# A change to a kernel

A Trainium2 kernel in raw Bass. Each change is traced through the code before it is run; then its result is given, and at the end why.

## The inputs

From the reference program:

~~~python
D_MODEL = 1024
BATCH = 1
SEQ = 256
DEPTH = 1
N_META = 16
HEAD_DIM = 64
SWA_Q_HEADS = D_MODEL // (2 * HEAD_DIM)
SWA_KV_HEADS = max(SWA_Q_HEADS // 4, 1)
SWA_GROUP = SWA_Q_HEADS // SWA_KV_HEADS
FOX_HEADS = D_MODEL // (2 * HEAD_DIM)
SWA_Q_W = SWA_Q_HEADS * HEAD_DIM
SWA_KV_W = SWA_KV_HEADS * HEAD_DIM
FOX_W = FOX_HEADS * HEAD_DIM
D_MIX = SWA_Q_W + FOX_W
OFF_QA = SWA_Q_W
OFF_KA = OFF_QA + SWA_KV_W
OFF_VA = OFF_KA + SWA_KV_W
OFF_QB = OFF_VA + FOX_W
OFF_KB = OFF_QB + FOX_W
OFF_VB = OFF_KB + FOX_W
D_PROJ = OFF_VB + FOX_HEADS
WINDOW = 128
BLOCK = 128
N_BUCKETS = 32
MAX_DISTANCE = 128
D_FF = -(-8 * D_MODEL // (3 * 256)) * 256
EPS = 1e-6
NEG_INF = -1e30
ROPE_THETA = 10000.0
NEG_INF_2 = -1e30
SWA_HEADS = 8
SWA_KV_HEADS_2 = 2
SWA_GROUP_2 = SWA_HEADS // SWA_KV_HEADS_2
SWA_HEAD_DIM = 64
SWA_WINDOW = 128
SWA_BLOCK = 128
MLA_HEADS = 8
MLA_Q_RANK = 256
MLA_KV_RANK = 128
MLA_NOPE_DIM = 64
MLA_ROPE_DIM = 32
MLA_V_DIM = 64
MLA_Q_BLOCK = 128
N_MOD = 6
def setup_inputs(seed=0):
    out = dict(first_inputs(seed))
    for name, value in second_inputs(seed + 1).items():
        if name != "x":
            out[name + "_2"] = value
    return out
def setup_inputs(seed=0):
    import zlib
    import numpy as np
    out = dict(_drawn_inputs(seed))
    spreads = {}
    factors = {'sinks': 8.0,
     'b_ada_2': 4.651,
     'swa_sink_2': 8.0,
     'mla_q_norm_2': 8.0,
     'mla_kv_norm_2': 8.0,
     'out_norm_swa_2': 102.644,
     'out_norm_mla_2': 106.204,
     'final_norm_2': 20.724,
     'w_peer_query_2': 5.998,
     'peer_sub_keys_2': 6.145,
     'peer_expert_u_2': 6.957,
     'peer_expert_v_2': 6.133}
    for name, (base, spread) in spreads.items():
        noise = np.random.default_rng([zlib.crc32(name.encode()), seed]).standard_normal(out[name].shape)
        drawn = base * np.exp(spread * noise) if base else spread * noise
        out[name] = __import__('jax').numpy.asarray(drawn.astype(out[name].dtype))
    for name, factor in factors.items():
        out[name] = (out[name] * factor).astype(out[name].dtype)
    return out
~~~

## The kernel

This version passes the check below. Parts that the changes do not touch are left out, as marked.

~~~python
from contextlib import ExitStack
import numpy as np
import concourse.bass as bass
from concourse import mybir
F32 = mybir.dt.float32
F32R = mybir.dt.float32r
BF16 = mybir.dt.bfloat16
U32 = mybir.dt.uint32
ALU = mybir.AluOpType
ACT = mybir.ActivationFunctionType
AX_X = mybir.AxisListType.X
P = 128
D = 1024
DC = D // P
SEQ = 256
META = 16
N1 = SEQ + META
N2 = SEQ
HEADS = 8
DH = 64
FF = 2816
FC = FF // P
# ... lines 23 to 27 left out
MAX_DISTANCE = 128
NOPE = 64
ROPE = 32
QK = NOPE + ROPE
QR_C = 2
KEYS = 128
TOPK = 16
PAIRS = HEADS * TOPK
TILE_COLS = [(0, P), (P, P), (2 * P, META)]
# ... lines 37 to 42 stand in the diff
T_V1 = T_QK1 + N_QK1
T_OUT1 = T_V1 + N_V1
T_FFN = T_OUT1 + N_OUT
T_DOWN = T_FFN + N_FFN
T_QK2 = T_DOWN + N_DOWN
T_V2 = T_QK2 + N_QK2
T_OUT2 = T_V2 + N_V2
T_QUERY = T_OUT2 + N_OUT
# ... lines 51 to 54 left out
assert T_UP % RING == 0
WHOLE = [*range(T_V1, T_V1 + N_V1), *range(T_V2, T_V2 + N_V2), *range(T_SUB, T_SUB + N_SUB)]
def split_of(t):
    assert t not in WHOLE
# ... lines 59 to 70 left out
VEC = {}
_at = 0
for _name, _n in (("pre_mix", DC), ("post_mix", DC), ("pre_ffn", DC), ("post_ffn", DC), ("b_ada", 6 * DC),
                  ("q_norm", QR_C), ("kv_norm", 1), ("out_norm", DC), ("final", DC),
                  ("sinks1", HEADS), ("sinks2", HEADS)):
    VEC[_name] = (_at, _n)
    _at += _n
N_VEC = _at
SLOT_HEAD = [c + 4 * half for c in range(4) for half in range(2)]
# ... lines 80 to 101 left out
def shape_constants():
    out = np.zeros((P, N_CONST), np.float32)
    def put(name, a):
        at, n = CONST[name]
        assert a.shape[1] == n
        out[:a.shape[0], at:at + n] = a
# ... lines 108 to 151 left out
def build(nc, x_t, weights, w_ada, cond_row, up_experts, down_experts, small, vectors, w_f, b_f, rel, const, scratch, out):
    ctx = ExitStack()
    with ctx:
        base = -(-nc.sbuf_base // 32) * 32
        top = [0]
        def put(name, shape, at=None, dt=F32):
            cols = int(np.prod(shape[1:]))
            if at is None:
                at = top[0]
                top[0] += cols
            return nc.alloc_sbuf_tensor_at(name, shape, dt, offset=base + 4 * at, align_bytes=4).ap()
        ring = put("ring", [P, RING, D])
        ring_low = put("ring_low", [P, RING, D], 0, F32R)
        w_high = put("w_high", [P, HIGHS, D], dt=F32R)
# ... lines 166 to 169 left out
        vec = put("vec", [P, N_VEC])
        modv = put("modv", [P, 6 * DC])
# ... lines 172 to 182 left out
        assert base + 4 * top[0] <= nc.sbuf_usable_end
        end = top[0]
# ... lines 185 to 191 left out
        cond = put("cond", [P, D], top[0] - D)
        rstds = [put(f"rstd{i}", [P, N1]) for i in range(2)]
        rstd = rstds[0]
        small_sb = put("small_sb", [P, QR_C * HEADS * QK + HEADS * (NOPE + DH)])
        w_f_sb = put("w_f_sb", [P, DC, HEADS])
        bf_sb = put("bf_sb", [P, 1])
        rel_sb = put("rel_sb", [P, HEADS])
        cum_q = put("cum_q", [P, 3, HEADS])
# ... lines 200 to 206 stand in the diff
        v_nat = put("v_nat", [P, 3, N_V1 * P])
        score_at = top[0]
        probs_t = [put(f"probs_t{i}", [P, 3, 4 * P]) for i in range(2)]
        score = [put("score0", [P, 4, N1 + 2]), put("score1", [P, 4, N1 + 2]), put("score2", [P, 4, N1 + 2], squares_at)]
        normed1 = put("normed1", [P, DC, N1], score_at)
        rope_tmp2 = put("rope_tmp2", [P, DC, N2], score_at)
        mixed_at = top[0]
        mixed = put("mixed", [P, DC, N1])
        f_work = put("f_work", [P, 6, N1], mixed_at)
        bias_at = top[0]
        bias1 = put("bias1", [P, HEADS, N1])
        bias_vec = put("bias_vec", [P, N_BIAS], top[0])
        bias0, biasm = put("bias0", [P, HEADS, N1 - P]), put("biasm", [P, HEADS, META])
        fox1, fox0, foxm = put("fox1", [P, HEADS, N1]), put("fox0", [P, HEADS, N1 - P]), put("foxm", [P, HEADS, META])
        print("free", end - top[0], end-bias_at)
        assert top[0] <= end
# ... lines 223 to 232 stand in the diff
        query = put("query", [P, 16, N2])
        spare = put("spare", [P, 16, P], query_at)
        cand = put("cand", [P, HEADS, TOPK * TOPK], query_at + 16 * P)
        cand2 = put("cand2", [P, HEADS, TOPK * TOPK], query_at)
        top_v, top_i, top_if = (put(n, [P, 16, TOPK]) for n in ("top_v", "top_i", "top_if"))
        best_v, best_i, best_a, best_f = (put(n, [P, HEADS, TOPK]) for n in ("best_v", "best_i", "best_a", "best_f"))
        assert top[0] <= end
        last_keys = arena + (KEYS - RING) * N2
        late1, late2 = x_at + (DC + 4) * N1, x_at + 4 * N1
        hot1 = [put(f"hot1_{at}", [P, 2, GROUP, HALF], at, BF16) for at in (last_keys, late1)]
        gated1 = [put(f"gated1_{at}", [P, 2, 3, GROUP, HALF], at + GROUP * HALF, BF16) for at in (last_keys, late1)]
        hot2 = [put(f"hot2_{at}", [P, 2, GROUP, KEYS], at, BF16) for at in (last_keys + 4 * GROUP * HALF, late2)]
        zeros = put("zeros", [P, 512], late2 + GROUP * KEYS)
        assert GROUP * (4 * HALF + KEYS) <= RING * N2 and 4 * GROUP * HALF <= 4 * N1 and GROUP * KEYS + 512 <= 4 * N1
        psum = ctx.enter_context(nc.psum_tensor("psum", [P, 8, 512], F32))
# ... lines 248 to 254 stand in the diff
            cond_set ada_used mod_set
            scores_done scores_read max_set exp_done probs_set probs_turned probs_t_set
            attended mixed_set modulated resid_set silu_set ffn_act_set ffn_high_set ffn_low_set
            rot_done rope_set k_rope_set mla_up_done mla_up_set
            keys_scored keys_evacuated topk_set gate_exp_set gates_ready choice_turned choice_t_set
            gate_parts_set hot1_set hot2_set hot1_gated ones_restored gates_done gates_used gelu_set zeros_set
            picked_high_set picked_low_set final_set out_stored vector_step scalar_step
        """.split()
        s = {n: ctx.enter_context(nc.semaphore(n)) for n in names}
        x_landed = [ctx.enter_context(nc.semaphore(f"x_landed{i}")) for i in range(4)]
        landed = [ctx.enter_context(nc.semaphore(f"landed{i}")) for i in range(RING)]
        ada_landed = [ctx.enter_context(nc.semaphore(f"ada_landed{i}")) for i in range(2)]
        cond_landed = ctx.enter_context(nc.semaphore("cond_landed"))
        def vcol(name, j=0):
            at, n = VEC[name]
            assert j < n
            return vec[:, at + j:at + j + 1]
# ... lines 272 to 278 left out
        units1 = [(kind, g, qt) for kind in (0, 1) for g in (0, 1) for qt in (0, 1, 2)]
        units2 = [(kind, g, qt) for kind in (2, 3) for g in (0, 1) for qt in (0, 1)]
        units = units1 + units2
# ... lines 282 to 287 left out
        def key_blocks(u):
            kind, _, qt = units[u]
            k0 = shape_of(u)[0]
            last = 3 if kind < 2 else 2
            first = qt if kind < 2 else 0
            return [(t, TILE_COLS[t][0] - k0, TILE_COLS[t][1]) for t in range(first, last)]
# ... lines 294 to 300 left out
            return units[u][0] in (0, 2)
        block = ctx.enter_context(nc.Block())
        @block.sync
        def _(sp):
            for q in range(4):
                sp.dma_start(resid[:, 2 * q:2 * q + 2, :], x_t[:, 2 * q:2 * q + 2, :]).then_inc(x_landed[q], 16)
            for slot in range(RING):
                sp.dma_start(ring[:, slot, :], weights[slot]).then_inc(landed[slot], 16)
# ... lines 309 to 315 stand in the diff
                with sp.Fori(start, tiles // RING) as i:
                    for slot in range(RING):
                        sp.wait_ge(s["tile_used"], i * RING + (first - start * RING) + slot - RING + 1)
                        sp.dma_start(ring[:, slot, :], source[bass.ds(i * RING + slot, 1)].rearrange("a p n -> p (a n)")).then_inc(landed[slot], 16)
            for q in range(4):
                sp.wait_ge(s["final_set"], q + 1)
                sp.dma_start(out[:, 2 * q:2 * q + 2, :], lin_out[:, 2 * q:2 * q + 2, 0:N2]).then_inc(s["out_stored"], 16)
            sp.wait_ge(s["out_stored"], 4 * 16)
        @block.gpsimd
        def _(pool):
            nc.gpsimd.memset(ones[:, :], 1.0).then_inc(s["ones_set"], 1)
            nc.gpsimd.memset(eps[:, :], EPS).then_inc(s["ones_set"], 1)
# ... lines 328 to 334 stand in the diff
            def rows(section, nq, nk):
                at, _, _, u0 = section
                return bass.AP(scratch.tensor, scratch.offset + at - u0 - (nq - 1), [[1, nq], [N_BIAS, HEADS], [1, nk]])
            pool.dma_start(fox1[:, :, 0:P], rows(BIAS_OWN, P, P)).then_inc(s["bias_tables_landed"], 16)
            pool.dma_start(fox1[:, :, P:2 * P], rows(BIAS_PREV, P, P)).then_inc(s["bias_tables_landed"], 16)
            pool.dma_start(fox1[:, :, 2 * P:N1], rows(BIAS_META1, P, META)).then_inc(s["bias_tables_landed"], 16)
# ... lines 341 to 350 stand in the diff
                nc.gpsimd.tensor_tensor(ring_low[:, t % RING, :], ring[:, t % RING, :], w_high[:, n % HIGHS, :].bitcast(F32),
                                        ALU.subtract).then_inc(s["pool_low_set"], 1)
            def pool_lows(t, i=0):
                if by_pool(t + LEAD):
                    pool_low(t + LEAD, i)
            def gate_rows(n, g, b, place):
                shape = [P, 3, GROUP, HALF]
                gates = gate_parts[:, :, bass.ds(g * GROUP, GROUP)].unsqueeze(3).broadcast_to(shape)
                pool.wait_ge(s["hot1_set"], n + 1)
                nc.gpsimd.tensor_tensor(gated1[place][:, b], hot1[place][:, b].unsqueeze(1).broadcast_to(shape), gates,
                                        ALU.mult).then_inc(s["hot1_gated"], 1)
# ... lines 362 to 364 left out
            with pool.Fori(0, HALF // RING) as i:
# ... lines 366 to 368 left out
            with pool.Fori(0, HALF // RING - 1) as i:
# ... lines 370 to 378 left out
            with pool.Fori(0, HALF // RING) as i:
# ... lines 380 to 382 left out
            with pool.Fori(HALF // RING, KEYS // RING - 1) as i:
# ... lines 384 to 390 left out
        def _(act):
            steps = [0]
            def step(ins):
                steps[0] += 1
                ins.then_inc(s["scalar_step"], 1)
            def settle():
                act.wait_ge(s["scalar_step"], steps[0])
            act.dma_start(vec[:, :], vectors).then_inc(s["first_landed"], 16)
            act.dma_start(w_f_sb, w_f).then_inc(s["first_landed"], 16)
            act.dma_start(bf_sb[0:HEADS, :], b_f).then_inc(s["first_landed"], 16)
            act.dma_start(rel_sb[0:BUCKETS, :], rel).then_inc(s["first_landed"], 16)
            act.dma_start(consts[0:BUCKETS, FEW_ROWS - 2 * P:], const[0:BUCKETS, FEW_ROWS:]).then_inc(s["first_landed"], 16)
# ... lines 403 to 406 left out
            def factors(n, *sizes):
                for m, chunks in enumerate(sizes):
                    act.wait_ge(s["norm_summed"], norms[0] + m + 1)
                    step(nc.scalar.activation(rstds[m][:, 0:n], bank[7 - m][:, 0:n], ACT.Ln, bias=eps[:, 0:1], scale=1.0 / (chunks * P)))
                settle()
# ... lines 412 to 421 left out
            def high_to(t):
                while next_high[0] < t:
# ... lines 424 to 441 left out
            act.wait_ge(s["ones_set"], 2)
# ... lines 443 to 451 left out
            step(nc.scalar.activation(f_work[0:HEADS, 1, :], f_work[0:HEADS, 0, :], ACT.Abs))
            settle()
            step(nc.scalar.activation(f_work[0:HEADS, 2, :], f_work[0:HEADS, 1, :], ACT.Exp, scale=-1.0))
            settle()
            nc.scalar.activation(f_work[0:HEADS, 1, :], f_work[0:HEADS, 2, :], ACT.Ln, bias=ones[0:HEADS, 0:1]).then_inc(s["forget_exp"], 1)
            act.wait_ge(cond_landed, 16)
            nc.scalar.activation(cond[:, :], cond[:, :], ACT.Silu).then_inc(s["cond_set"], 1)
# ... lines 459 to 494 left out
            attention(0, len(units1))
            act.wait_ge(s["mixed_set"], len(units1))
            x_highs(mixed, N1, None)
            def take_outputs(r0, last_tile):
                for j in range(DC):
                    evacuate(r0 + j, last_tile(j), lin_out[:, j, :], bank[(r0 + j) % 4][:, 0:N1])
                    if j % 2:
                        act.wait_ge(s["proj_evacuated"], r0 + j + 1)
                        square(lin_out[:, j - 1:j + 1, :], j - 1, N1)
            def resid_squares(n, before):
                for q in range(4):
                    act.wait_ge(s["resid_set"], before + q + 1)
                    square(resid[:, 2 * q:2 * q + 2, 0:n], 2 * q, n)
            take_outputs(R_OUT1, lambda j: T_OUT1 + j)
            factors(N1, DC)
            resid_squares(N1, 0)
            factors(N1, DC)
            x_highs(normed, N1, 4)
            def loop_high(i, t):
                n = split_of(t)
                act.wait_ge(landed[t % RING], (i + t // RING + 1) * 16)
                act.wait_ge(s["tile_used"], i * RING + t - HIGHS + 1)
                nc.scalar.activation(w_high[:, n % HIGHS, :], ring[:, t % RING, :], ACT.Copy).then_inc(s["high_set"], 1)
            def silu(j, k):
                act.wait_ge(s["tile_used"], j * 2 + T_FFN + 2)
# ... lines 520 to 523 left out
            def silu_pair(i, k):
# ... lines 525 to 531 left out
                if not (unrolled and j == 0):
                    ffn_highs(j - 1, slice(j - 1, j) if unrolled else bass.ds(j - 1, 1), (k - 1) % 4)
            for k in range(4):
                silu_pair(0, k)
            with act.Fori(1, FC // 4) as i:
                for k in range(4):
                    silu_pair(i, k)
            for k in range(FC % 4):
                silu_pair(FC // 4, k)
            ffn_highs(FC - 1, slice(FC - 1, FC), (FC - 1) % 4)
            next_high[0] = T_DOWN + LEAD
            take_outputs(R_DOWN, lambda j: T_DOWN + (j * FC + FC - 1) // DC)
# ... lines 544 to 546 left out
            def add_shift(n, at):
                for q in range(5):
                    if q < 4:
                        for c in (2 * q, 2 * q + 1):
                            act.wait_ge(s["modulated"], n * DC + c + 1)
                            step(nc.scalar.activation(normed[:, c, 0:N2], normed[:, c, 0:N2], ACT.Identity,
                                                      bias=modv[:, at + c:at + c + 1]))
# ... lines 554 to 557 left out
            for j in range(N_QK2):
                r = R_QK2 + j
                evacuate(r, T_QK2 + j, qk[:, j, 0:N2], bank[r % 4][:, 0:N2], scale=0.125 if j < 4 else 1.0)
# ... lines 561 to 576 left out
            attention(len(units1), len(units))
            act.wait_ge(s["mixed_set"], len(units))
# ... lines 579 to 603 left out
            def gelus(first, last):
                with act.Fori(first, last) as i:
                    for k in range(RING):
                        loop_high(i, T_UP + k + LEAD)
                        e = i * RING + k
                        gelu(e, bass.ds(e, 1), k % 4)
# ... lines 610 to 623 left out
            def down_operands(first, last):
                with act.Fori(first, last) as i:
                    for k in range(RING):
                        loop_high(i, T_DOWN_E + k + LEAD)
                        picked_high(bass.ds(i * RING + k + LEAD, 1), (k + LEAD) % 4)
# ... lines 629 to 646 left out
        def _(pe):
# ... lines 648 to 690 left out
            pe.wait_ge(s["ones_set"], 1)
            sum_squares(N1)
            pe.wait_ge(s["first_landed"], 16 * 5)
            hot = cst("bucket", BUCKETS)
            nc.tensor.matmul(bank[4][0:HEADS, 0:512], rel_sb[0:BUCKETS, :], hot[:, 0:512], start=True, stop=True)
            nc.tensor.matmul(bank[5][0:HEADS, 0:N_BIAS - 512], rel_sb[0:BUCKETS, :], hot[:, 512:N_BIAS],
                             start=True, stop=True).then_inc(s["bias_summed"], 1)
            for c in range(DC):
                if c % 2 == 0:
                    pe.wait_ge(s["normed_set"], c // 2 + 1)
                ins = nc.tensor.matmul(bank[0][0:HEADS, 0:N1], w_f_sb[:, c, :], normed1[:, c, :], start=(c == 0), stop=(c == DC - 1))
# ... lines 702 to 708 stand in the diff
                    pe.wait_ge(s["bias_taken"], n - 3)
                nc.tensor.matmul(bank[4 + n % 4][0:rows, 0:cols], cst("flip")[0:rows, P - rows:P], src, start=True, stop=True).then_inc(s["bias_flipped"], 1)
            def spread(h):
                if h >= 2:
                    pe.wait_ge(s["fox_tables_set"], h - 1)
                sel = cst("select", HEADS).rearrange("p (h n) -> p h n", n=P)
                nc.tensor.matmul(bank[5 + h % 2][:, 0:N1], sel[:, h, :], f_work[0:HEADS, 5, :], start=True, stop=True).then_inc(s["cum_spread"], 1)
            natural(R_V1, T_V1, TILE_COLS, normed1)
# ... lines 717 to 728 left out
            def scores(u):
                kind, g, _ = units[u]
                k0, nk, q0, nq = shape_of(u)
                if u not in (0, len(units1)):
# ... lines 733 to 755 left out
            def attend(u):
# ... lines 757 to 759 left out
                if u > 0:
                    pe.wait_ge(s["mixed_set"], u)
# ... lines 762 to 780 left out
            attention(0, len(units1))
# ... lines 782 to 797 left out
            with pe.Fori(1, FC // 4) as i:
                for k in range(4):
                    gate_up(i, k)
            for k in range(FC % 4):
                gate_up(FC // 4, k)
            pe.wait_ge(s["ffn_low_set"], FC)
            for j in range(DC):
                b = bank_free(R_DOWN + j)
                for f in range(FC):
                    n = j * FC + f
# ... lines 808 to 810 left out
                    ins = nc.tensor.matmul(b[:, 0:N1], low, ffn_high[:, f, :], start=False, stop=(f == FC - 1))
# ... lines 812 to 817 left out
            for j in range(N_QK2):
                linear(R_QK2 + j, T_QK2 + j, N2, 3 if j == 0 else None)
            natural(R_V2, T_V2, TILE_COLS[0:2], normed)
            sum_pair(0, range(QR_C), N2)
            sum_pair(2, range(2, 3), N2, 6, 1)
            pe.wait_ge(s["proj_evacuated"], R_OUT2)
            for j in range(5):
                ins = nc.tensor.matmul(flat[:, j * N2:(j + 1) * N2], cst("rot64"), qk[:, j, 0:N2], start=True, stop=True)
            ins.then_inc(s["rot_done"], 1)
# ... lines 827 to 832 stand in the diff
                for c in range(QR_C):
                    ins = nc.tensor.matmul(flat[0:QK, h * N2:(h + 1) * N2], w_q[:, c, h * QK:(h + 1) * QK], normed[:, c, 0:N2],
                                           start=(c == 0), stop=(c == QR_C - 1))
            ins.then_inc(s["mla_up_done"], 1)
            pe.wait_ge(s["rope_set"], 2)
            pe.wait_ge(s["normed_set"], 10)
            for t in range(2):
                ins = nc.tensor.matmul(bank[4 + t][:, :], normed[:, 2, t * P:(t + 1) * P], w_kv[:, :, NOPE:NOPE + DH], start=True, stop=True)
# ... lines 841 to 852 left out
            attention(len(units1), len(units))
# ... lines 854 to 893 left out
            with pe.Fori(1, HALF // RING) as i:
# ... lines 895 to 907 left out
            with pe.Fori(1, HALF // RING - 1) as i:
# ... lines 909 to 935 left out
            with pe.Fori(1, HALF // RING) as i:
# ... lines 937 to 940 left out
            with pe.Fori(HALF // RING, KEYS // RING) as i:
# ... lines 942 to 946 left out
        def _(dve):
            steps = [0]
            def step(ins):
                steps[0] += 1
                ins.then_inc(s["vector_step"], 1)
            def settle():
                dve.wait_ge(s["vector_step"], steps[0])
            def normalise(dst, src, gain, chunks, n, factor=rstd):
                for c in chunks:
                    ins = nc.vector.scalar_tensor_tensor(out=dst[:, c, 0:n], in0=src[:, c, 0:n], scalar=vcol(gain[0], gain[1] + c),
                                                         in1=factor[:, 0:n], op0=ALU.mult, op1=ALU.mult)
                return ins
            next_low = [0]
# ... lines 960 to 964 left out
            def low_to(t):
                while next_low[0] < t:
                    if not (next_low[0] in WHOLE or by_pool(next_low[0])):
                        low(next_low[0])
                    next_low[0] += 1
# ... lines 970 to 987 left out
                        chunk_pair(q).then_inc(s["normed_set"], 1)
                    if q:
                        x_low_pair(k, q - 1, dst, n)
            def pair(q):
                return range(2 * q, 2 * q + 2)
            next_ada = [0]
            def modulation(n):
                for j in range(next_ada[0], min(next_ada[0] + n, N_ADA)):
# ... lines 996 to 1002 stand in the diff
            low_to(LEAD)
            dve.wait_ge(s["rstd_set"], 1)
            layer_input(0, lambda q: normalise(normed1, resid, ("pre_mix", 0), pair(q), N1), normed1)
            dve.wait_ge(s["bias_summed"], 1)
            m = cst("bmask", HEADS)
            nc.vector.tensor_tensor(bias_vec[0:HEADS, 0:512], bank[4][0:HEADS, :], m[:, 0:512], ALU.add).then_inc(s["bias_vec_set"], 1)
            nc.vector.tensor_tensor(bias_vec[0:HEADS, 512:N_BIAS], bank[5][0:HEADS, 0:N_BIAS - 512], m[:, 512:N_BIAS],
                                    ALU.add).then_inc(s["bias_vec_set"], 1)
            dve.wait_ge(s["proj_evacuated"], 1)
            nc.vector.tensor_scalar(f_work[0:HEADS, 0, :], f_work[0:HEADS, 0, :], bf_sb[0:HEADS, 0:1], None, ALU.add).then_inc(s["forget_set"], 1)
            step(nc.vector.memset(f_work[0:HEADS, 4, :], 1.0))
            dve.wait_ge(s["forget_exp"], 1)
            step(nc.vector.scalar_tensor_tensor(out=f_work[0:HEADS, 3, :], in0=f_work[0:HEADS, 0, :], scalar=0.0,
                                                in1=f_work[0:HEADS, 1, :], op0=ALU.min, op1=ALU.subtract))
            settle()
            before = None
            for t in (2, 1, 0):
# ... lines 1020 to 1022 left out
                nc.vector.tensor_tensor_scan(f_work[0:HEADS, 5, c0:c0 + n], f_work[0:HEADS, 4, c0:c0 + n], f_work[0:HEADS, 3, c0:c0 + n],
                                             0.0 if before is None else before, ALU.mult, ALU.add).then_inc(s["cum_set"], 1)
                before = f_work[0:HEADS, 5, c0 + n - 1:c0 + n]
            while next_low[0] < T_V1:
                low_to(next_low[0] + 1)
                modulation(1)
            modulation(3)
            dve.wait_ge(s["bias_taken"], len(flips))
            dve.wait_ge(s["cum_turned"], 1)
            step(nc.vector.tensor_copy(cum_q[:, 0:2, :], bank[4][:, 0:2 * HEADS].rearrange("p (t h) -> p t h", h=HEADS)))
            step(nc.vector.tensor_copy(cum_q[0:META, 2, :], bank[4][0:META, 2 * HEADS:3 * HEADS]))
            settle()
            for h in range(HEADS):
                dve.wait_ge(s["cum_spread"], h + 1)
                b = bank[5 + h % 2]
                nc.vector.scalar_tensor_tensor(out=fox1[:, h, :], in0=b[:, 0:N1], scalar=cum_q[:, 0, h:h + 1], in1=cst("causal1"),
                                               op0=ALU.add, op1=ALU.add)
                nc.vector.scalar_tensor_tensor(out=fox0[:, h, :], in0=b[:, P:N1], scalar=cum_q[:, 1, h:h + 1], in1=cst("causal0"),
                                               op0=ALU.add, op1=ALU.add)
                nc.vector.scalar_tensor_tensor(out=foxm[0:META, h, :], in0=b[0:META, 2 * P:N1], scalar=cum_q[0:META, 2, h:h + 1],
# ... lines 1043 to 1049 stand in the diff
                sc = score[u % 3]
                src = psum[0:nq, 0:4, 0:nk]
                dve.wait_ge(s["scores_done"], u + 1)
                if u >= 3:
                    dve.wait_ge(s["probs_turned"], u - 2)
                if has_sink(u):
                    at = VEC["sinks1" if kind == 0 else "sinks2"][0] + 4 * g
                    step(nc.vector.tensor_copy(sc[0:nq, :, nk:nk + 1], vec[0:nq, at:at + 4].unsqueeze(2)))
                    settle()
                if kind == 3:
                    ins = nc.vector.tensor_copy(sc[0:nq, :, 0:nk], src)
                else:
# ... lines 1062 to 1065 left out
                    ins = nc.vector.tensor_tensor(sc[0:nq, :, 0:nk], src, table, ALU.add)
# ... lines 1067 to 1070 left out
                step(nc.vector.tensor_reduce(st[0:nq, 0:4], sc[0:nq, :, 0:n], AX_X, ALU.max))
                settle()
                nc.vector.tensor_scalar(st[0:nq, 4:8], st[0:nq, 0:4], -1.0, None, ALU.mult).then_inc(s["max_set"], 1)
            def divide(u):
# ... lines 1075 to 1077 left out
                step(nc.vector.reciprocal(st[0:nq, 12:16], st[0:nq, 8:12]))
                settle()
                nc.vector.tensor_tensor(score[u % 3][0:nq, :, 0:nk], score[u % 3][0:nq, :, 0:nk],
                                        st[0:nq, 12:16].unsqueeze(2).broadcast_to([nq, 4, nk]), ALU.mult).then_inc(s["probs_set"], 1)
            def take_mixed(u):
                kind, g, _ = units[u]
                _, _, q0, nq = shape_of(u)
                dve.wait_ge(s["attended"], u + 1)
                c = 4 * (kind % 2) + 2 * g
                nc.vector.tensor_copy(mixed[:, c:c + 2, q0:q0 + nq],
                                      bank[7][:, 0:2 * P].rearrange("p (c q) -> p c q", q=P)[:, :, 0:nq]).then_inc(s["mixed_set"], 1)
            def attention(u0, u1):
# ... lines 1090 to 1099 stand in the diff
                for q in range(5):
                    if q < 4:
                        step(normalise(lin_out, lin_out, (gain, 0), pair(q), N1))
                    if q:
                        dve.wait_ge(s["vector_step"], steps[0] - (q < 4))
                        c = slice(2 * q - 2, 2 * q)
# ... lines 1106 to 1121 stand in the diff
            layer_input(2, lambda q: normalise(normed, resid, ("pre_ffn", 0), pair(q), N1))
            def ffn_lows(j, at, k):
                dve.wait_ge(s["ffn_high_set"], j + 1)
                nc.vector.tensor_tensor(ffn_low[:, at, :], silu_sb[:, k:k + 1, :], ffn_high[:, at, :].bitcast(F32), ALU.subtract).then_inc(s["ffn_low_set"], 1)
            def gate_pair(i, k):
                j = i * 4 + k
                unrolled = isinstance(i, int)
                for d in (0, 1):
                    loop_low(i, T_FFN + 2 * k + LEAD + d)
                dve.wait_ge(s["silu_set"], j + 1)
                nc.vector.tensor_tensor(silu_sb[:, k, :], silu_sb[:, k, :], bank[2 * k + 1][:, 0:N1], ALU.mult).then_inc(s["ffn_act_set"], 1)
                if not (unrolled and j == 0):
# ... lines 1134 to 1147 stand in the diff
                for c in range(DC):
                    nc.vector.scalar_tensor_tensor(out=normed[:, c, 0:N2], in0=resid[:, c, 0:N2],
                                                   scalar=modv[:, scale_at + c:scale_at + c + 1],
                                                   in1=rstd[:, 0:N2], op0=ALU.mult, op1=ALU.mult).then_inc(s["modulated"], 1)
            dve.wait_ge(s["rstd_set"], 5)
            modulate(0, DC)
            x_lows(3, normed, N2)
            low_to(T_OUT2 + LEAD)
            cos, sin = (cst(n).unsqueeze(1).broadcast_to([P, 5, N2]) for n in ("cos64", "sin64"))
            dve.wait_ge(s["proj_evacuated"], R_QK2 + 5)
            step(nc.vector.tensor_tensor(rope_q[:, 0:5, :], qk[:, 0:5, 0:N2], cos, ALU.mult))
            dve.wait_ge(s["rot_done"], 1)
            step(nc.vector.tensor_tensor(rope_tmp2[:, 0:5, :], flat[:, 0:5 * N2].rearrange("p (a n) -> p a n", n=N2), sin, ALU.mult))
            settle()
            nc.vector.tensor_tensor(rope_q[:, 0:5, :], rope_q[:, 0:5, :], rope_tmp2[:, 0:5, :], ALU.add).then_inc(s["rope_set"], 1)
# ... lines 1163 to 1165 left out
            step(nc.vector.tensor_tensor(rope_tmp2[rr, 0, :], bank[4][rr, 0:N2], cst("sin32")[rr, :], ALU.mult))
            step(nc.vector.tensor_tensor(rope_tmp2[rr, 1, :], qk[rr, 8, 0:N2], cst("cos32")[rr, :], ALU.mult))
            settle()
            nc.vector.tensor_tensor(rope_tmp2[rr, 5, :], rope_tmp2[rr, 0, :], rope_tmp2[rr, 1, :], ALU.add).then_inc(s["rope_set"], 1)
# ... lines 1170 to 1173 left out
            nc.vector.scalar_tensor_tensor(out=normed[:, 2, 0:N2], in0=qk[:, 7, 0:N2], scalar=vcol("kv_norm"), in1=rstds[1][:, 0:N2],
                                           op0=ALU.mult, op1=ALU.mult).then_inc(s["normed_set"], 1)
# ... lines 1176 to 1180 left out
            step(nc.vector.tensor_tensor(rope_tmp2[rr, :, :], flat[rr, 0:HEADS * N2].rearrange("p (a n) -> p a n", n=N2), sin, ALU.mult))
            step(nc.vector.tensor_tensor(q_mla[rr, :, :], q_mla[rr, :, :], cos, ALU.mult))
            settle()
            nc.vector.tensor_tensor(q_mla[rr, :, :], q_mla[rr, :, :], rope_tmp2[rr, :, :], ALU.add).then_inc(s["rope_set"], 1)
            attention(len(units1), len(units))
            dve.wait_ge(s["rstd_set"], 9)
            layer_input(4, lambda q: normalise(normed, mixed, ("out_norm", 0), pair(q), N2, rstds[q // 2]))
            for j in range(DC):
                r = R_OUT2 + j
                low_to(T_OUT2 + j + 1 + LEAD)
                dve.wait_ge(s["tile_used"], T_OUT2 + j + 1)
                ins = nc.vector.scalar_tensor_tensor(out=resid[:, j, 0:N2], in0=bank[r % 4][:, 0:N2], scalar=modv[:, 2 * DC + j:2 * DC + j + 1],
                                                     in1=resid[:, j, 0:N2], op0=ALU.mult, op1=ALU.add)
# ... lines 1194 to 1197 left out
            low_to(T_UP + LEAD)
# ... lines 1199 to 1201 left out
            def relief(columns):
                since[0] += columns + 60
                if since[0] > PACE and next_low[0] < before_gates:
                    since[0] -= PACE
                    low_to(next_low[0] + 1)
            def top16(src, other, values, where, n):
                for a in range(n):
                    step(nc.vector.max(values[:, a, 0:8], src[:, a, :]))
                    relief(src.shape[2])
                settle()
                for a in range(n):
                    step(nc.vector.max_index(where[:, a, 0:8].bitcast(U32), values[:, a, 0:8], src[:, a, :]))
                    relief(src.shape[2])
                for a in range(n):
                    step(nc.vector.match_replace(other[:, a, :], values[:, a, 0:8], src[:, a, :], LOWEST))
                    relief(src.shape[2])
                settle()
                for a in range(n):
                    step(nc.vector.max(values[:, a, 8:16], other[:, a, :]))
                    relief(src.shape[2])
                settle()
                for a in range(n):
                    step(nc.vector.max_index(where[:, a, 8:16].bitcast(U32), values[:, a, 8:16], other[:, a, :]))
                    relief(src.shape[2])
                settle()
# ... lines 1227 to 1229 left out
            for tt in range(2):
                top16(keys_s[:, tt], spare, top_v, top_i, 16)
                step(nc.vector.tensor_copy(top_if[:, :, :], top_i[:, :, :].bitcast(U32)))
                tv = top_v[:, :, :].rearrange("p (h a) k -> p h a k", a=2)
                step(nc.vector.tensor_tensor(cand[:, :, :].rearrange("p h (a b) -> p h a b", b=TOPK),
                                             tv[:, :, 0, :].unsqueeze(3).broadcast_to(grid),
                                             tv[:, :, 1, :].unsqueeze(2).broadcast_to(grid), ALU.add))
                settle()
# ... lines 1238 to 1240 left out
                step(nc.vector.tensor_tensor(pairs(2), best_v[:, :, :], best_v[:, :, 0:1].broadcast_to([P, HEADS, TOPK]), ALU.subtract))
                tif = top_if[:, :, :].rearrange("p (h a) k -> p h a k", a=2)
                h4 = cand2[:, :, :].rearrange("p h (a b) -> p h a b", b=TOPK)
                for a, (op, by) in enumerate(((ALU.logical_shift_right, 4), (ALU.bitwise_and, 15))):
                    step(nc.vector.tensor_scalar(best_a[:, :, :].bitcast(U32), best_i[:, :, :].bitcast(U32), by, None, op))
                    settle()
                    step(nc.vector.tensor_copy(best_f[:, :, :], best_a[:, :, :].bitcast(U32)))
                    settle()
                    step(nc.vector.tensor_tensor(h4, best_f[:, :, :].unsqueeze(3).broadcast_to(grid), iota16, ALU.is_equal))
                    settle()
                    relief(HEADS * TOPK * TOPK)
                    step(nc.vector.tensor_tensor(h4, h4, tif[:, :, a, :].unsqueeze(2).broadcast_to(grid), ALU.mult))
                    settle()
                    relief(HEADS * TOPK * TOPK)
                    step(nc.vector.tensor_reduce(pairs(a), h4, AX_X, ALU.add))
                    settle()
                    relief(HEADS * TOPK * TOPK)
            nc.vector.tensor_copy(best_f[:, 0, 0:1], choice[:, 2, 0, 0:1]).then_inc(s["topk_set"], 1)
            low_to(before_gates)
            dve.wait_ge(s["gate_exp_set"], 1)
            exps = choice[:, 2].rearrange("p a (h k) -> p (a h) k", k=TOPK)
            step(nc.vector.tensor_reduce(gate_sum[:, :], exps, AX_X, ALU.add))
            settle()
            step(nc.vector.reciprocal(gate_sum[:, :], gate_sum[:, :]))
            settle()
            nc.vector.tensor_tensor(exps, exps, gate_sum[:, :].unsqueeze(2).broadcast_to([P, 2 * HEADS, TOPK]), ALU.mult).then_inc(s["gates_ready"], 1)
            low_to(T_UP + HALF + LEAD)
            dve.wait_ge(s["choice_t_set"], 1)
            gates = choice_t[:, 2, :]
            for part in range(3):
                ins = nc.vector.tensor_copy(gate_parts[:, part, :], gates)
                if part < 2:
                    step(ins)
                    settle()
                    step(nc.vector.tensor_tensor(gates, gates, gate_parts[:, part, :], ALU.subtract))
                    settle()
            ins.then_inc(s["gate_parts_set"], 1)
            def hot_rows(n, g, b, place, first=0):
                def chosen(kind, width):
                    return choice_t[:, kind, bass.ds(g * GROUP, GROUP)].unsqueeze(2).broadcast_to([P, GROUP, width])
                if not isinstance(n, int) or n >= 2:
                    dve.wait_ge(s["gates_done"], n - 1)
                nc.vector.tensor_tensor(hot1[place][:, b], iota[:, first:first + HALF].unsqueeze(1).broadcast_to([P, GROUP, HALF]),
# ... lines 1284 to 1286 left out
            def apply_gates(n, g, b, first, late=0):
                dve.wait_ge(s["gates_done"], n + 1)
                a = acts[:, first:first + HALF, bass.ds(g * GROUP, GROUP)]
                nc.vector.tensor_tensor(a, a, bank[4 * late + b][:, 0:GROUP * HALF].rearrange("p (t n) -> p n t", n=HALF), ALU.mult).then_inc(s["gates_used"], 1)
# ... lines 1291 to 1295 left out
            with dve.Fori(1, HALF // RING - 1) as i:
# ... lines 1297 to 1323 left out
            with dve.Fori(1, HALF // RING - 1) as i:
                for k in range(RING):
                    loop_low(i, T_DOWN_E + k + LEAD)
                    e = i * RING + k + LEAD
                    picked_low(e, bass.ds(e, 1), (k + LEAD) % 4)
# ... lines 1329 to 1340 left out
            with dve.Fori(HALF // RING, KEYS // RING - 1) as i:
                for k in range(RING):
                    loop_low(i, T_DOWN_E + k + LEAD)
                    e = i * RING + k + LEAD
                    picked_low(e, bass.ds(e, 1), (k + LEAD) % 4)
# ... lines 1346 to 1349 left out
            for c in range(DC):
                ins = nc.vector.scalar_tensor_tensor(out=resid[:, c, 0:N2], in0=flat[:, c * N2:(c + 1) * N2],
                                                     scalar=modv[:, 5 * DC + c:5 * DC + c + 1], in1=resid[:, c, 0:N2],
                                                     op0=ALU.mult, op1=ALU.add)
# ... lines 1354 to 1363 left out
def kernel(x, meta_tokens, rel_bias, ln_pre_mix, ln_post_mix, ln_pre_ffn, ln_post_ffn, w_in, b_forget,
# ... lines 1365 to 1377 left out
    gate_up = w_gate_up[0].reshape(D, 2, FC, P).transpose(0, 2, 1, 3).reshape(D, 2 * FF)
    down = w_down[0].reshape(FC, P, DC, P).transpose(2, 0, 1, 3).reshape(FC, DC, P, P).transpose(0, 2, 1, 3).reshape(FC, P, D)
    out1 = cat([w_out[0][:512][swa], w_out[0][512:]], 0)
    out2 = cat([w_out_2[0][:512][swa], w_out_2[0][512:]], 0)
    sub = peer_sub_keys_2[0].reshape(2, 8, KEYS, P).transpose(0, 3, 1, 2).reshape(2, P, D)
# ... lines 1383 to 1388 left out
    up_experts = peer_expert_u_2[0].reshape(KEYS, KEYS, DC, P).transpose(0, 3, 2, 1).reshape(KEYS, P, D)
    down_experts = peer_expert_v_2[0].reshape(KEYS, KEYS, D)
    small = cat([w_mla_q_up_2[0].reshape(QR_C, P, HEADS * QK).transpose(1, 0, 2).reshape(P, -1), w_mla_kv_up_2[0]], 1)
    slots = np.array(SLOT_HEAD)
    vectors = cat([
# ... lines 1394 to 1396 left out
        np.broadcast_to(sinks[0][slots], (P, HEADS)), np.broadcast_to(swa_sink_2[0][slots], (P, HEADS)),
    ], 1)
    arrays = {
        "x_t": x_t, "weights": weights, "w_ada": w_ada_2[0].T.reshape(N_ADA, P, D), "cond_row": c_2[0], "up_experts": up_experts, "down_experts": down_experts, "small": small,
        "vectors": vectors, "w_f": f_b.reshape(DC, P, HEADS).transpose(1, 0, 2), "b_f": b_forget.reshape(HEADS, 1),
        "rel": rel_bias[:, slots], "const": shape_constants(),
# ... lines 1403 to 1408 left out
    build(nc, *[aps[n] for n in ("x_t", "weights", "w_ada", "cond_row", "up_experts", "down_experts", "small", "vectors", "w_f", "b_f", "rel", "const")],
          scratch, out)
    got = run_bass_kernel_spmd(nc, [arrays], core_ids=[0]).results[0]["out_t"]
    got = got.transpose(2, 1, 0).reshape(N2, D)
    return np.ascontiguousarray(cat([got[P:], got[:P]], 0)[None])
~~~

## The check

Each version is built for the chip and then run in the instruction-level simulator with its race detector on. The run must end, and the outputs must be finite and agree with the reference within bounds. A version can fail by a data race, a semaphore race, a deadlock, NaN or inf, wrong values, a read of memory that it has not written, or a refusal by the build. The simulator fills memory that was never written with NaN and refuses most reads of bytes that still belong to an earlier tile.

## Change 1, to the kernel above

~~~diff
--- before.py
+++ after.py
@@ -37,6 +37,7 @@
 RING = 8
 HIGHS = 4
 LEAD = 3
+ADA_FIRST = 24
 N_QK1, N_V1, N_OUT, N_QK2, N_V2, N_QUERY, N_SUB = 13, 5, DC, 9, 1, 16, 2
 N_FFN, N_DOWN, N_ADA = 2 * FC, FC, 6 * DC
 T_QK1 = 0
@@ -200,7 +201,6 @@
         stats = [put(f"stats{i}", [P, 16]) for i in range(2)]
         lin_at = top[0]
         lin_out = put("lin_out", [P, DC, N1])
-        ada_slots = put("ada_slots", [P, 2, D], lin_at)
         ffn_at = top[0]
         qk = put("qk", [P, N_QK1, N1])
         k_mla = qk[:, 0:HEADS, 0:N2]
@@ -223,10 +223,11 @@
         normed = put("normed", [P, DC, N1], bias_at)
         rope_q = put("rope_q", [P, 5, N2], bias_at + DC * N1)
         q_mla = put("q_mla", [P, HEADS, N2], bias_at + DC * N1 + 5 * N2)
+        ada_slots = [put("ada_slots0", [P, 2, D], lin_at), put("ada_slots1", [P, 2, D], end - 2 * D)]
         ffn_high = put("ffn_high", [P, FC, N1], ffn_at, F32R)
         ffn_low = put("ffn_low", [P, FC, N1], ffn_at + FC * N1, F32R)
         silu_sb = put("silu_sb", [P, 4, N1], ffn_at + 2 * FC * N1)
-        assert ffn_at + 2 * FC * N1 + 4 * N1 <= bias_at + DC * N1 + 5 * N2 + DC * N2 and 2 * FC * N1 <= bias_at - ffn_at
+        assert ffn_at + 2 * FC * N1 + 4 * N1 <= end - 2 * D and 2 * FC * N1 <= bias_at - ffn_at
         top[0] = arena + KEYS * N2 // 2
         keys_s = put("keys_s", [P, 2, 16, P])
         query_at = top[0]
@@ -248,7 +249,7 @@
         bank = [psum[:, b, :] for b in range(8)]
         flat = psum[:, :, :].rearrange("p b n -> p (b n)")
         names = """
-            first_landed consts_landed ones_set bias_summed bias_vec_set bias_vec_stored
+            first_landed consts_landed small_landed ones_set bias_summed bias_vec_set bias_vec_stored
             bias_tables_landed bias_flipped bias_taken squared norm_summed rstd_set normed_set
             high_set low_set pool_low_set tile_used x_high_set x_low_set proj_evacuated
             forget_done forget_set forget_exp cum_set cum_turned cum_q_set cum_spread fox_tables_set
@@ -309,7 +310,6 @@
             sp.dma_start(consts[:, 0:FEW_ROWS - 2 * P], const[:, 2 * P:FEW_ROWS]).then_inc(s["consts_landed"], 16)
             sp.dma_start(ident[:, :], const[:, 0:P]).then_inc(s["consts_landed"], 16)
             sp.dma_start(iota[:, :], const[:, P:2 * P]).then_inc(s["consts_landed"], 16)
-            sp.dma_start(small_sb, small).then_inc(s["consts_landed"], 16)
             for first, n, source in ((RING, T_UP, weights), (T_UP, T_DOWN_E, up_experts), (T_DOWN_E, T_END, down_experts)):
                 start = 1 if first == RING else 0
                 tiles = n - first + start * RING
@@ -328,7 +328,7 @@
             pool.wait_ge(s["norm_summed"], 1)
             pool.dma_start(cond[:, :], cond_row.partition_broadcast(P)).then_inc(cond_landed, 16)
             for j in range(2):
-                pool.dma_start(ada_slots[:, j, :], w_ada[j]).then_inc(ada_landed[j], 16)
+                pool.dma_start(ada_slots[0][:, j, :], w_ada[j]).then_inc(ada_landed[j], 16)
             pool.wait_ge(s["bias_vec_set"], 2)
             pool.dma_start(scratch, bias_vec[0:HEADS, :]).then_inc(s["bias_vec_stored"], 16)
             pool.wait_ge(s["bias_vec_stored"], 16)
@@ -341,10 +341,17 @@
             pool.dma_start(fox0[:, :, 0:P], rows(BIAS_OWN, P, P)).then_inc(s["bias_tables_landed"], 16)
             pool.dma_start(fox0[:, :, P:N1 - P], rows(BIAS_META0, P, META)).then_inc(s["bias_tables_landed"], 16)
             pool.dma_start(foxm[0:META, :, :], rows(BIAS_MM, META, META)).then_inc(s["bias_tables_landed"], 16)
-            with pool.Fori(1, N_ADA // 2) as i:
-                for j in range(2):
-                    pool.wait_ge(s["ada_used"], i * 2 + j - 1)
-                    pool.dma_start(ada_slots[:, j, :], w_ada[bass.ds(i * 2 + j, 1)].rearrange("a p n -> p (a n)")).then_inc(ada_landed[j], 16)
+            def ada_tiles(first, last, slots):
+                with pool.Fori(first, last) as i:
+                    for j in range(2):
+                        pool.wait_ge(s["ada_used"], i * 2 + j - 1)
+                        pool.dma_start(slots[:, j, :], w_ada[bass.ds(i * 2 + j, 1)].rearrange("a p n -> p (a n)")).then_inc(ada_landed[j], 16)
+            ada_tiles(1, ADA_FIRST // 2, ada_slots[0])
+            pool.dma_start(small_sb, small).then_inc(s["small_landed"], 16)
+            pool.wait_ge(s["mixed_set"], len(units1))
+            for j in range(2):
+                pool.dma_start(ada_slots[1][:, j, :], w_ada[ADA_FIRST + j]).then_inc(ada_landed[j], 16)
+            ada_tiles(ADA_FIRST // 2 + 1, N_ADA // 2, ada_slots[1])
             def pool_low(t, i=0):
                 n = split_of(t)
                 pool.wait_ge(s["high_set"], i * RING + n + 1)
@@ -702,7 +709,7 @@
             ins.then_inc(s["forget_done"], 1)
             for j in range(N_QK1):
                 linear(R_QK1 + j, T_QK1 + j, N1, 0 if j == 0 else None)
-            pe.wait_ge(s["consts_landed"], 16 * 4)
+            pe.wait_ge(s["consts_landed"], 16 * 3)
             pe.wait_ge(s["bias_tables_landed"], 16 * 6)
             for n, (src, _, rows, cols) in enumerate(flips):
                 if n >= 4:
@@ -827,6 +834,7 @@
             nc.tensor.matmul(bank[4][:, 0:N2], cst("rot32"), qk[:, 8, 0:N2], start=True, stop=True).then_inc(s["rot_done"], 1)
             w_q = small_sb[:, 0:QR_C * HEADS * QK].rearrange("p (c n) -> p c n", c=QR_C)
             w_kv = small_sb[:, QR_C * HEADS * QK:2560].rearrange("p (h n) -> p h n", h=HEADS)
+            pe.wait_ge(s["small_landed"], 16)
             pe.wait_ge(s["rope_set"], 1)
             pe.wait_ge(s["normed_set"], 9)
             for h in range(HEADS):
@@ -996,7 +1004,7 @@
                     if j == 0:
                         dve.wait_ge(s["cond_set"], 1)
                     dve.wait_ge(ada_landed[j % 2], 16 * (j // 2 + 1))
-                    w = ada_slots[:, j % 2, :]
+                    w = ada_slots[j >= ADA_FIRST][:, j % 2, :]
                     nc.vector.tensor_tensor_reduce(w, w, cond[:, :], 1.0, 0.0, ALU.mult, ALU.add, modv[:, j:j + 1]).then_inc(s["ada_used"], 1)
                 next_ada[0] = min(next_ada[0] + n, N_ADA)
             dve.wait_ge(s["first_landed"], 16 * 5)
@@ -1043,7 +1051,6 @@
                                                in1=cst("causalm", META), op0=ALU.add, op1=ALU.add).then_inc(s["fox_tables_set"], 1)
                 if h % 2:
                     modulation(2)
-            modulation(2)
             def add_bias(u):
                 kind, g, qt = units[u]
                 _, nk, _, nq = shape_of(u)
@@ -1090,10 +1097,10 @@
                 for u in range(u0, u1 + 2):
                     if u < u1:
                         add_bias(u)
-                        modulation(1)
                     if u0 < u < u1 + 1:
                         divide(u - 1)
-                        modulation(1)
+                        if next_ada[0] < ADA_FIRST:
+                            modulation(1)
                     if u > u0 + 1:
                         take_mixed(u - 2)
             def add_normed(gain):
@@ -1106,16 +1113,8 @@
                         nc.vector.tensor_tensor(resid[:, c, :], resid[:, c, :], lin_out[:, c, :], ALU.add).then_inc(s["resid_set"], 1)
             low_to(T_OUT1 + LEAD)
             attention(0, len(units1))
-            modulation(N_ADA)
             x_lows(1, mixed, N1)
             low_to(T_FFN + LEAD)
-            b0 = VEC["b_ada"][0]
-            dve.wait_ge(s["ada_used"], N_ADA)
-            step(nc.vector.tensor_tensor(modv[:, :], modv[:, :], vec[:, b0:b0 + 6 * DC], ALU.add))
-            settle()
-            for k in (1, 4):
-                ins = nc.vector.tensor_scalar(modv[:, k * DC:(k + 1) * DC], modv[:, k * DC:(k + 1) * DC], 1.0, None, ALU.add)
-            ins.then_inc(s["mod_set"], 1)
             dve.wait_ge(s["rstd_set"], 2)
             add_normed("post_mix")
             dve.wait_ge(s["rstd_set"], 3)
@@ -1134,14 +1133,25 @@
                     ffn_lows(j - 1, slice(j - 1, j) if unrolled else bass.ds(j - 1, 1), (k - 1) % 4)
             for k in range(4):
                 gate_pair(0, k)
+                modulation(1)
             with dve.Fori(1, FC // 4) as i:
                 for k in range(4):
                     gate_pair(i, k)
             for k in range(FC % 4):
                 gate_pair(FC // 4, k)
+                modulation(1)
             ffn_lows(FC - 1, slice(FC - 1, FC), (FC - 1) % 4)
             next_low[0] = T_DOWN + LEAD
-            low_to(T_QK2 + LEAD)
+            while next_low[0] < T_QK2 + LEAD:
+                low_to(next_low[0] + 1)
+                modulation(1)
+            b0 = VEC["b_ada"][0]
+            dve.wait_ge(s["ada_used"], N_ADA)
+            step(nc.vector.tensor_tensor(modv[:, :], modv[:, :], vec[:, b0:b0 + 6 * DC], ALU.add))
+            settle()
+            for k in (1, 4):
+                ins = nc.vector.tensor_scalar(modv[:, k * DC:(k + 1) * DC], modv[:, k * DC:(k + 1) * DC], 1.0, None, ALU.add)
+            ins.then_inc(s["mod_set"], 1)
             dve.wait_ge(s["rstd_set"], 4)
             add_normed("post_ffn")
             def modulate(n, scale_at):
~~~

### Trace

1. The hunks, in order.
- ADA_FIRST = 24 is added, while N_ADA = 6*8 = 48.
- `ada_slots` becomes two pairs: one at `lin_at`, one at `end - 2 * D`. The silu assertion is tightened to `end - 2 * D`.
- `small_landed` is added. The `small_sb` load moves from sync to pool, and PE's `consts_landed` wait drops from 64 to 48.
- The pool loop is split at tile 24. The second half waits `mixed_set` >= 12.
- DVE takes `ada_slots[j >= ADA_FIRST]`.
- `modulation` calls are removed before and inside attention and added in the FFN and the down lows. The b_ada add and `mod_set` move after the down lows.

2. Do the early tiles number exactly 24 before the pool passes to slots1? The `while next_low[0] < T_V1` loop runs from 3 to 13 if nothing else advanced it, so 10 tiles. `modulation(3)` gives 13 and the fox loop adds 4*2, giving 21. In attention, `if next_ada[0] < ADA_FIRST` takes tiles 21, 22 and 23 at u = 1, 2, 3. Even with a shorter first loop there are 12 chances. Tiles 0..23 are therefore used before the twelfth `mixed_set`.

3. Slot reuse. `ada_tiles(1, 12, slots0)`: i=1, j=0 waits `ada_used` 1 and overwrites tile 0. i=11, j=1 waits 22 and overwrites tile 21. Tiles 24 and 25 go to fresh slots. i=13, j=0 waits 25, which means tile 24 is used. i=23, j=1 waits 46, so tile 45 is used.
The landed counts run on: tile 24 waits `ada_landed[0]` 16*13. Tile 22's 16*12 was already waited for before `mixed_set` 12, so two loads do not share a partial count there. The counts match.

4. Slots1 memory. The bias region holds 2*(2176 + 1152 + 128) = 6912 columns, so `end - 2048` is at or beyond bias_at + 4864. `normed` ends at bias_at + 2176. The fox tables are read by `add_bias`, before DVE's twelfth `mixed_set`, and pool waits on that. `q_mla` (bias_at + 3456 to 5504) may overlap, but its writes come in layer 2 behind `modulated`, which DVE issues after all uses. `silu_sb` is covered by the assertion. No clash appears here.

5. `small_sb`: its only printed readers are `w_q` and `w_kv`, behind `pe.wait_ge(s["small_landed"], 16)`. The three remaining const loads make 48. This closes.

6. Can pool's long wait lock anything? Pool now waits for `ada_used` 46, reached in the down lows. That needs no pool low unless `by_pool` covers FFN or down tiles; its definition is left out. The visible pool loops are over expert tiles. No cycle is shown.

7. Do the tiles all get used? The FFN gives 4 + (22 % 4 = 2) = 6, tiles 24..29. The down loop has 22 trips (`T_DOWN + 3` to `T_QK2 + 3`), so tiles 30..47 are taken at trips 0..17. `ada_used` reaches 48.

8. The other operand of each reduction is `cond[:, :]`, whose life is now longer. Where is it? `cond = put("cond", [P, D], top[0] - D)` advances nothing: it lies over the last 1024 columns of whatever was allocated just before it. The line naming that buffer is left out (185 to 191). Printed lines narrow it down: pool waits `norm_summed` 1 before loading cond, which is the point at which the squares have been read. `score2` is also placed at `squares_at`, with 4*274 = 1096 columns. A squares buffer of 8*272 = 2176 columns leaves columns 1152..2175 for cond, just clear of score2. That fits the tail of squares closely.

9. Who writes squares after attention 1? ACT's `take_outputs(R_OUT1, ...)` calls `square(lin_out[...], j - 1, N1)`, then `resid_squares(N1, 0)`. Chunks 4,5 cover columns 1088..1631 and chunks 6,7 cover 1632..2175, so cond is overwritten.
In the old order `modulation(N_ADA)` stood before `x_lows(1, mixed, N1)`. PE needs those lows for OUT1 and ACT squares only PE's result, so the last cond read came before. The removed line carried this protection.

10. Consequence for tiles 24..29: DVE has passed `rstd_set` 3, so those reads are ordered after the squares. They read squares in place of silu(cond), which gives finite, wrong modulation.

11. Are the down-phase reads ordered with `take_outputs(R_DOWN, ...)`? Output j needs down tile (22j + 21)//8, so j = 5 needs 131//8 = 16. ACT's square of chunks 4,5 therefore follows use of T_DOWN + 16. DVE does the low of T_DOWN + 16 at trip 13 and then `modulation(1)` on tile 43, with 44, 45, ... after it.
PE may use tile 16 as soon as that low is signalled, and ACT may square while DVE still reads cond for tile 43. Nothing on the printed lines makes ACT wait for `ada_used`, and the low's increment precedes the modulation. The overlap is columns 1152..1631, a read against a write from two engines with no wait between them.

12. Does a different pair close it? Chunks 2,3 end at 1088, outside cond. Chunks 6,7 need down tile 21, whose low at trip 18 follows tile 47, so that pair is ordered. Chunks 4,5 alone stay open. DVE's later lows may wait on ACT's highs, but that holds only later trips and not tile 43, already issued behind low 16.

13. `mod_set` moved later: its printed consumers are in layer 2, and DVE's own `modulate` comes after it. The second `settle()` precedes the `+ 1.0` operations. The 1.0 results are read by `modulate` after `dve.wait_ge(s["rstd_set"], 4)` and add_normed's settles, with many instructions between. This is not a concern.

14. Weighing. The slots, counts and small load hold. The fault is cond's lifetime: it rests in the squares tail, which ACT rewrites after attention 1 and again in the down projection. Values are wrong on every schedule, but they show only at the final comparison. The unordered read and write in the down phase stops the run earlier under the race detector. The forecast is a data race on cond/squares, with wrong values as the runner-up. The hidden layout lines leave some doubt.

Verdict before the run: it fails with a data race (chance of passing: 12 in 100).

### Result

The version read memory that it had not written, or went out of bounds.

~~~text
RuntimeError: Attempt to read data for sbuf tensor cond_67 (id: 24) accessed memory that's potentially conflicting with
  - squares_66 (line 163, 
~~~

## Trying a fix

Step 9 found this fault: `cond_67` (id 24) is the vector of step 8, and `squares_66`, to which the message's line 163 belongs before the text is cut, is the buffer written over it. Reads after attention 1 need a copy elsewhere, made before `x_lows(1, mixed, N1)`.

~~~diff
--- before.py
+++ after.py
@@ -225,8 +225,9 @@
         q_mla = put("q_mla", [P, HEADS, N2], bias_at + DC * N1 + 5 * N2)
         ada_slots = [put("ada_slots0", [P, 2, D], lin_at), put("ada_slots1", [P, 2, D], end - 2 * D)]
+        conds = [cond, put("cond_late", [P, D], end - 3 * D)]
         ffn_high = put("ffn_high", [P, FC, N1], ffn_at, F32R)
         ffn_low = put("ffn_low", [P, FC, N1], ffn_at + FC * N1, F32R)
         silu_sb = put("silu_sb", [P, 4, N1], ffn_at + 2 * FC * N1)
-        assert ffn_at + 2 * FC * N1 + 4 * N1 <= end - 2 * D and 2 * FC * N1 <= bias_at - ffn_at
+        assert ffn_at + 2 * FC * N1 + 4 * N1 <= end - 3 * D and 2 * FC * N1 <= bias_at - ffn_at
         top[0] = arena + KEYS * N2 // 2
         keys_s = put("keys_s", [P, 2, 16, P])
@@ -1006,5 +1007,5 @@
                     dve.wait_ge(ada_landed[j % 2], 16 * (j // 2 + 1))
                     w = ada_slots[j >= ADA_FIRST][:, j % 2, :]
-                    nc.vector.tensor_tensor_reduce(w, w, cond[:, :], 1.0, 0.0, ALU.mult, ALU.add, modv[:, j:j + 1]).then_inc(s["ada_used"], 1)
+                    nc.vector.tensor_tensor_reduce(w, w, conds[j >= ADA_FIRST][:, :], 1.0, 0.0, ALU.mult, ALU.add, modv[:, j:j + 1]).then_inc(s["ada_used"], 1)
                 next_ada[0] = min(next_ada[0] + n, N_ADA)
             dve.wait_ge(s["first_landed"], 16 * 5)
@@ -1114,4 +1115,6 @@
             low_to(T_OUT1 + LEAD)
             attention(0, len(units1))
+            step(nc.vector.tensor_copy(conds[1][:, :], cond[:, :]))
+            settle()
             x_lows(1, mixed, N1)
             low_to(T_FFN + LEAD)
~~~

The copy is settled before the lows that lead to ACT's squares, so tiles 24 to 47 no longer read the squares buffer. Its 1024 columns start at or beyond `bias_at + 3840`, above `normed` (2176) and `silu_sb` (160), below `ada_slots1`. The fox tables there are dead after attention 1, and `q_mla` comes after the last modulation. The main risk is a second fault in left-out lines, such as pool's long wait meeting `by_pool`. Chance of passing: 80 in 100.

The patched version passed the check.

The run confirms that the refused read is gone and that no further fault hid behind it in the check; the patched version was not run on a chip. The patch cures the fault, since tiles 24 to 47 read `cond_late`, whose bytes no printed line writes between the copy and the use of tile 47. It gives up 1024 more columns and puts one settled DVE copy ahead of `x_lows(1, mixed, N1)`. That PE waits for those lows before OUT1, and so that ACT's squares follow the copy, rests on left-out lines. No run tested the `settle()` or the tightened assertion alone.

## Why change 1 failed

The deciding rule comes from the check's own text: the simulator refuses most reads of bytes that still belong to an earlier tile. Here `cond` was read on bytes that had last been written as `squares`. Before the change, `modulation(N_ADA)` stood ahead of `x_lows(1, mixed, N1)`, the lows of the input to OUT1, whose results ACT squares; the copy now takes that place. The message names `squares_66`, but the lines that size and write it are left out, so the column ranges of steps 8, 9, 11 and 12 remain inferred. A chip would be harmed too (not run): by the code's own order the reduction would multiply by squares instead of silu(cond), giving wrong modulation.

The trace in hindsight. Steps 8 to 10 reached the cause; step 14 went wrong. It wrote that the wrong values "show only at the final comparison" and put the race of step 11 first. It assumed, without testing, that the simulator lets an aliased read through.

Step 10 had already ordered tile 24's read behind `rstd_set` 3, so behind ACT's squares, on every schedule. That read comes in the FFN, well before tile 43 in the down lows. The certain fault was therefore also the earlier one.

Step 13 also speaks of printed consumers of `mod_set`, but no printed line waits on it; the printed layer 2 lines only read `modv`. Its "second `settle()`" is also wrong: the moved block has a single `settle()`, between the b_ada add and the `+ 1.0` operations.

The recounted numbers hold: 21 tiles before attention, 6 in the FFN, 18 in the down lows, tile 43 beside low 16. The race of step 11 was not reported by the run; it remains an argument on paper. The patched version does not have it, since tiles from 24 on read `conds[1]`, which ACT's squares do not touch.

To carry over. When a change delays the last read of a buffer placed over another by explicit offset, find the next write under the other name. If that write is ordered first, expect this simulator to refuse the read before any wrong value is compared; if nothing orders the two, they race.
